# A change to a kernel

A Trainium2 kernel in raw Bass. Each change is traced through the code before it is run; then its result is given, and at the end why.

## The inputs

From the reference program:

~~~python
D_MODEL = 1024
BATCH = 1
SEQ = 1024
DEPTH = 1
MLA_HEADS = 8
QK_NOPE = 64
QK_ROPE = 32
V_HEAD = 64
Q_LORA = 384
KV_LORA = 256
ROPE_THETA = 10000.0
Q_BLOCK = 128
LRU_WIDTH = D_MODEL
LRU_BLOCKS = 8
LRU_BLOCK = LRU_WIDTH // LRU_BLOCKS
CONV_WIDTH = 4
LRU_C = 8.0
D_FF = 2816
FFN_RES_WEIGHT = 0.5
NORM_EPS = 1e-6
IN_SPLITS = (Q_LORA, KV_LORA, QK_ROPE, LRU_WIDTH, LRU_WIDTH, D_MODEL, D_MODEL)
D_IN = Q_LORA + KV_LORA + QK_ROPE + 2 * LRU_WIDTH + 2 * D_MODEL
kernel_name = 'hybrid_mla_rglru_macaron_sandwich'
~~~

The reference program's inputs, by name, type and shape:

~~~text
x: float32 [1, 1024, 1024]
positions: int32 [1, 1024]
ffn1_pre_g: float32 [1, 1024]
ffn1_w_gate: float32 [1, 1024, 2816]
ffn1_w_up: float32 [1, 1024, 2816]
ffn1_w_down: float32 [1, 2816, 1024]
ffn1_post_g: float32 [1, 1024]
mix_pre_g: float32 [1, 1024]
w_in: float32 [1, 1024, 4768]
q_norm_g: float32 [1, 384]
w_uq: float32 [1, 384, 768]
kv_norm_g: float32 [1, 256]
w_ukv: float32 [1, 256, 1024]
w_o_mla: float32 [1, 512, 1024]
conv_w: float32 [1, 4, 1024]
conv_b: float32 [1, 1024]
w_rg: float32 [1, 8, 128, 128]
b_rg: float32 [1, 8, 128]
w_ig: float32 [1, 8, 128, 128]
b_ig: float32 [1, 8, 128]
lru_lambda: float32 [1, 1024]
w_o_lru: float32 [1, 1024, 1024]
w_out: float32 [1, 1024, 1024]
mix_post_g: float32 [1, 1024]
ffn2_pre_g: float32 [1, 1024]
ffn2_w_gate: float32 [1, 1024, 2816]
ffn2_w_up: float32 [1, 1024, 2816]
ffn2_w_down: float32 [1, 2816, 1024]
ffn2_post_g: float32 [1, 1024]
~~~

## The kernel

This version passes the check below. Parts that the changes do not touch are left out, as marked.

~~~python
from contextlib import ExitStack
import concourse.bass as bass
from concourse import mybir
F32 = mybir.dt.float32
F32R = mybir.dt.float32r
I32 = mybir.dt.int32
ALU = mybir.AluOpType
ACT = mybir.ActivationFunctionType
AX_X = mybir.AxisListType.X
P = 128
SEQ = 1024
D = 1024
DK = D // P
NT = SEQ // P
# ... lines 15 to 18 left out
QK = NOPE + ROPE
# ... lines 20 to 23 left out
class Core:
# ... lines 25 to 27 left out
    def sem(self, name):
        s = self.sems.enter_context(self.nc.semaphore(name))
        self.round.append(s)
        return s
# ... lines 32 to 39 left out
    def keep(self, name, shape, dtype=F32):
        return self.ctx.enter_context(self.nc.sbuf_tensor(name, shape, dtype))
# ... lines 42 to 48 left out
def split_hi(nc, hi, src):
    return nc.scalar.activation(hi, src, ACT.Copy)
def split_lo(nc, lo, src, hi):
    return nc.vector.tensor_tensor(lo, src, as_f32(hi), ALU.subtract)
def down_tiles(pe, c, tile_wait, d_tile):
    for j in range(2 * NT):
        t, dh = j // 2, j % 2
        tile_wait(j)
        out = c.ps[:, 4 + j % 4, :]
        for i, slot in ((0, 2), (1, 0)):
            lhs = (c.h_hi[:, i, t * P:(t + 1) * P], c.h_lo[:, i, t * P:(t + 1) * P])
            rhs = tuple(w[:, slot, dh * HALF:(dh + 1) * HALF] for w in (c.w_hi, c.w_lo))
            last = mm3(pe, out, lhs, rhs, i == 0, i == 1)
        last.then_inc(d_tile, 1)
def ffn_hidden(c, tag, w_gate, w_up, w_down):
# ... lines 64 to 68 left out
    gate_in, up_in, down_in = c.sem(tag + "gate_in"), c.sem(tag + "up_in"), c.sem(tag + "down_in")
    w_hi_done, w_split = c.sem(tag + "w_hi_done"), c.sem(tag + "w_split")
    gate_done, up_done = c.sem(tag + "gate_done"), c.sem(tag + "up_done")
    silu_done, h_done = c.sem(tag + "silu_done"), c.sem(tag + "h_done")
    h_hi_done, h_split = c.sem(tag + "h_hi_done"), c.sem(tag + "h_split")
    d_tile = c.sem(tag + "d_tile")
    y_done = c.sem(tag + "y_done")
    with nc.Block() as block:
        @block.sync
        def _(sp):
            def load(raw, dram, b, signal):
                sp.dma_start(raw[:, :, :], dram[:, :, bass.ts(b, 2 * P)]).then_inc(signal, 16)
# ... lines 81 to 92 left out
        def raw_of(kind, i):
            if kind == "down":
# ... lines 95 to 98 left out
        def slot(w, kind, i):
            s = w[:, slot_of(kind, i), :]
            return s if kind == "down" else s.rearrange("p (k f) -> p k f", k=DK)
        @block.scalar
        def _(act):
            def hi(kind, i, pair, free):
                act.wait_ge({"gate": gate_in, "up": up_in, "down": down_in}[kind], 16 * (pair + 1))
                if free is not None:
# ... lines 107 to 116 left out
            def h_hi(b, f):
                for half in range(2):
                    act.wait_ge(h_done, 4 * b + 2 * f + half + 1)
                    if not isinstance(b, int) or b > 0:
                        act.wait_ge(d_tile, b * 16)
# ... lines 122 to 132 left out
            def body(b, last):
                hi("down", 0, b - 1, (up_done, b * 4))
                silu(b, 0)
                hi("down", 1, b - 1, (gate_done, b * 4 + 2))
                hi("gate", 1, b, (up_done, b * 4 + 2))
                h_hi(b, 0)
                hi("up", 1, b, (d_tile, b * 16))
                if not last:
                    hi("gate", 0, b + 1, (d_tile, b * 16))
# ... lines 142 to 148 left out
            hi("down", 0, PAIRS - 1, (up_done, 4 * PAIRS))
            hi("down", 1, PAIRS - 1, (gate_done, 4 * PAIRS - 2))
        @block.vector
        def _(dve):
# ... lines 153 to 155 left out
            def hidden(b, f):
                for half in range(2):
# ... lines 158 to 162 left out
                    nc.vector.tensor_tensor(c.h32[:, half, :], c.silu[:, half, :], c.ps[:, 4 * f + 2 + half, :],
                                            ALU.mult).then_inc(h_done, 1)
            def h_lo(b, f):
                for half in range(2):
                    dve.wait_ge(h_hi_done, 4 * b + 2 * f + half + 1)
                    cols = bass.ts(half, HALF)
                    split_lo(nc, c.h_lo[:, f, cols], c.h32[:, half, :], c.h_hi[:, f, cols]).then_inc(h_split, 1)
            nc.vector.memset(c.y[:, :, :], 0.0).then_inc(y_done, 1)
            lo("gate", 0, 0)
            lo("up", 0, 1)
            hidden(0, 0)
            lo("gate", 1, 2)
            h_lo(0, 0)
            lo("up", 1, 3)
            lo("gate", 0, 4)
            lo("up", 0, 5)
            hidden(0, 1)
            h_lo(0, 1)
            def body(b, last):
                lo("down", 0, b * 6)
                lo("down", 1, b * 6 + 1)
                hidden(b, 0)
                lo("gate", 1, b * 6 + 2)
                dve.wait_ge(y_done, b * 16 - 15)
                for j in range(2 * NT):
                    dve.wait_ge(d_tile, b * 16 + (j - 15))
                    ysl = c.y[:, j // 2, bass.ts(j % 2, HALF)]
                    nc.vector.tensor_tensor(ysl, c.ps[:, 4 + j % 4, :], ysl, ALU.add).then_inc(y_done, 1)
                h_lo(b, 0)
                lo("up", 1, b * 6 + 3)
                if not last:
                    lo("gate", 0, b * 6 + 4)
                    lo("up", 0, b * 6 + 5)
                hidden(b, 1)
                h_lo(b, 1)
            with dve.Fori(1, PAIRS - 1) as b:
                body(b, False)
            body(PAIRS - 1, True)
            lo("down", 0, PAIRS * 6 - 2)
            lo("down", 1, PAIRS * 6 - 1)
        @block.tensor
        def _(pe):
            def project(kind, i, done):
                s = slot_of(kind, i)
                for half in range(2):
                    bank = 4 * i + (2 if kind == "up" else 0) + half
                    for k in range(DK):
                        lhs = tuple(w[:, s, k * P:(k + 1) * P] for w in (c.w_hi, c.w_lo))
                        rhs = tuple(u[:, k, half * HALF:(half + 1) * HALF] for u in (c.u_hi, c.u_lo))
                        last = mm3(pe, c.ps[:, bank, :], lhs, rhs, k == 0, k == DK - 1)
                    last.then_inc(done, 1)
            def gate_up(b, i, n):
                pe.wait_ge(w_split, n + 1)
                if not isinstance(b, int) or b > 0:
                    if i == 0:
                        pe.wait_ge(silu_done, b * 4 - 2)
                    else:
                        pe.wait_ge(y_done, b * 16 - 1)
                project("gate", i, gate_done)
                pe.wait_ge(w_split, n + 2)
                if not isinstance(b, int) or b > 0:
                    if i == 0:
                        pe.wait_ge(h_done, b * 4 - 2)
                    else:
                        pe.wait_ge(y_done, b * 16 + 1)
                project("up", i, up_done)
            gate_up(0, 0, 0)
            gate_up(0, 1, 2)
            with pe.Fori(1, PAIRS) as b:
                gate_up(b, 0, b * 6 - 2)
                pe.wait_ge(w_split, b * 6 + 2)
                pe.wait_ge(h_split, b * 4)
                def tile_wait(j):
                    if j == 0:
                        pe.wait_ge(h_done, b * 4)
                    elif j >= 4:
                        pe.wait_ge(y_done, b * 16 + (j - 18))
                down_tiles(pe, c, tile_wait, d_tile)
                gate_up(b, 1, b * 6 + 2)
def norm_stage(c, tag, x_dram=None, down=False, post_gain=None, pre_gain=None, res_gain=1.0, store=None):
    nc = c.nc
# ... lines 244 to 251 stand in the diff
    with ExitStack() as own:
        def sb(name, shape):
            return own.enter_context(nc.sbuf_tensor(tag + name, shape, F32))
        gains = sb("gains", [P, 2, D])
        squares = sb("squares", [P, 2, D])
        sums = sb("sums", [P, 2, NT])
        means = sb("means", [P, 2, NT])
# ... lines 259 to 264 stand in the diff
                for t in range(NT):
                    sp.dma_start(c.res[:, t, :], x_dram[t * P:(t + 1) * P, :]).then_inc(x_in[t], 16)
                    if t == 0 and pre:
                        sp.dma_start(gains[:, 1, :], pre_gain.partition_broadcast(P)).then_inc(gain_in, 16)
            elif pre:
                sp.dma_start(gains[:, 1, :], pre_gain.partition_broadcast(P)).then_inc(gain_in, 16)
            if post:
                sp.dma_start(gains[:, 0, :], post_gain.partition_broadcast(P)).then_inc(gain_in, 16)
            if store is not None:
                for t in range(NT):
                    sp.wait_ge(res_done, t + 1)
                    sp.dma_start(store[t * P:(t + 1) * P, :], c.res[:, t, :]).then_inc(stored, 16)
# ... lines 277 to 311 stand in the diff
                    else:
# ... lines 313 to 322 stand in the diff
                    split_hi(nc, c.u_hi[:, :, t * P:(t + 1) * P],
                             c.ps[:, b:b + 2, :].rearrange("p b (k f) -> p (b k) f", k=4)).then_inc(u_hi_done, 1)
        @block.gpsimd
        def _(pool):
            nc.gpsimd.memset(expo[:, :], -0.5).then_inc(power, 1)
            pool.wait_ge(power, 1)
            if post:
                pool.wait_ge(gain_in, 16 * (1 + pre))
                nc.gpsimd.tensor_scalar(gains[:, 0, :], gains[:, 0, :], res_gain, 0.0, ALU.mult, ALU.add).then_inc(gain_half, 1)
                pool.wait_ge(gain_half, 1)
            def rstd_of(t, which, signal, out, n):
                pool.wait_ge(signal, t + 1)
                nc.gpsimd.tensor_scalar(means[:, which, t:t + 1], sums[:, which, t:t + 1], 1.0 / D, EPS, ALU.mult,
                                        ALU.add).then_inc(eps_done, 1)
                pool.wait_ge(eps_done, n)
# ... lines 338 to 375 stand in the diff
                    cols = slice(t * P, (t + 1) * P)
                    split_lo(nc, c.u_lo[:, :, cols], c.ps[:, b:b + 2, :].rearrange("p b (k f) -> p (b k) f", k=4),
                             c.u_hi[:, :, cols]).then_inc(u_split, 1)
def ffn_buffers(c, own, tag):
    def sb(name, shape, dtype=F32):
        return own.enter_context(c.nc.sbuf_tensor(tag + name, shape, dtype))
    c.y = sb("y", [P, NT, D])
    c.h_hi, c.h_lo = sb("h_hi", [P, 2, SEQ], F32R), sb("h_lo", [P, 2, SEQ], F32R)
    c.w_hi, c.w_lo = sb("w_hi", [P, 3, 1024], F32R), sb("w_lo", [P, 3, 1024], F32R)
def ffn_streams(c, own, tag):
    def sb(name, shape, dtype=F32):
        return own.enter_context(c.nc.sbuf_tensor(tag + name, shape, dtype))
    c.raw_gate, c.raw_up = sb("raw_gate", [P, DK, 2 * P]), sb("raw_up", [P, DK, 2 * P])
    c.raw_down = sb("raw_down", [P, 2, D])
    c.silu, c.h32 = sb("silu", [P, 2, HALF]), sb("h32", [P, 2, HALF])
ROW_CONV_W, ROW_CONV_B, ROW_B_RG, ROW_B_IG, ROW_LAMBDA, ROW_QG, ROW_KVG = 0, 32, 40, 48, 56, 64, 67
PARAM_ROWS = 69
LRU_C = 8.0
TWO_PI = 6.283185307179586
PI_IN = 3.1415925
TURN = (6.28125, 0.0019340515136718750, TWO_PI - 6.28125 - 0.0019340515136718750)
MAGIC = 1.5 * 2.0 ** 23
THETA = 10000.0
MASKED = -1e30
CONV = 4
def constants(c, a):
    nc = c.nc
    zeroed, made, rows_in, turned = c.sem("c_zeroed"), c.sem("c_made"), c.sem("c_rows_in"), c.sem("c_turned")
    chain, abs_done, exp_done, rated = c.sem("c_chain"), c.sem("c_abs"), c.sem("c_exp"), c.sem("c_rated")
    with ExitStack() as own:
        def sb(name, shape, dtype=F32):
            return own.enter_context(nc.sbuf_tensor("c_" + name, shape, dtype))
        rows = sb("rows", [P, P])
        z, e, s, s2, poly = (sb(n, [P, DK]) for n in ("z", "e", "s", "s2", "poly"))
        block = own.enter_context(nc.Block())
        @block.sync
        def _(sp):
            for row, n, src in ((ROW_CONV_W, CONV * DK, a["conv_w"][0].rearrange("k (c p) -> (k c) p", p=P)),
                                (ROW_CONV_B, DK, a["conv_b"][0].rearrange("(c p) -> c p", p=P)),
                                (ROW_B_RG, DK, a["b_rg"][0]), (ROW_B_IG, DK, a["b_ig"][0]),
                                (ROW_LAMBDA, DK, a["lru_lambda"][0].rearrange("(c p) -> c p", p=P)),
                                (ROW_QG, QC, a["q_norm_g"][0].rearrange("(c p) -> c p", p=P)),
                                (ROW_KVG, KC, a["kv_norm_g"][0].rearrange("(c p) -> c p", p=P))):
                sp.dma_start(rows[row:row + n, :], src).then_inc(rows_in, 16)
        @block.gpsimd
        def _(pool):
            nc.gpsimd.memset(c.ident[:, :], 0.0).then_inc(zeroed, 1)
            pool.wait_ge(zeroed, 1)
            nc.gpsimd.affine_select(out=c.ident[:, :], in_=c.ident[:, :], compare_op=ALU.not_equal, fill=1.0, base=0,
                                    pattern=[[-1, P]], channel_multiplier=1).then_inc(made, 1)
        @block.tensor
        def _(pe):
            pe.wait_ge(made, 1)
            pe.wait_ge(rows_in, 16 * 7)
            pe.transpose(c.ps[:, 0, 0:PARAM_ROWS], rows[0:PARAM_ROWS, :], c.ident[0:PARAM_ROWS, 0:PARAM_ROWS])\
                .then_inc(turned, 1)
        @block.vector
        def _(dve):
            n = 0
            def link(ins):
                nonlocal n
                n += 1
                ins.then_inc(chain, 1)
                dve.wait_ge(chain, n)
            dve.wait_ge(turned, 1)
            link(nc.vector.tensor_copy(c.params[:, :], c.ps[:, 0, 0:PARAM_ROWS]))
            lam = c.params[:, ROW_LAMBDA:ROW_LAMBDA + DK]
            nc.vector.scalar_tensor_tensor(out=z[:, :], in0=lam, scalar=-1.0, in1=lam, op0=ALU.mult, op1=ALU.max)\
                .then_inc(abs_done, 1)
            dve.wait_ge(exp_done, 1)
            link(nc.vector.tensor_scalar(s2[:, :], e[:, :], 2.0, None, ALU.add))
            link(nc.vector.reciprocal(s2[:, :], s2[:, :]))
            link(nc.vector.tensor_tensor(s[:, :], e[:, :], s2[:, :], ALU.mult))
            link(nc.vector.tensor_tensor(s2[:, :], s[:, :], s[:, :], ALU.mult))
            link(nc.vector.memset(poly[:, :], 1.0 / 19))
            for odd in (17, 15, 13, 11, 9, 7, 5, 3, 1):
                link(nc.vector.tensor_tensor(poly[:, :], poly[:, :], s2[:, :], ALU.mult))
                link(nc.vector.tensor_scalar(poly[:, :], poly[:, :], 1.0 / odd, None, ALU.add))
            link(nc.vector.tensor_tensor(poly[:, :], poly[:, :], s[:, :], ALU.mult))
            link(nc.vector.tensor_scalar(poly[:, :], poly[:, :], 2.0, None, ALU.mult))
            link(nc.vector.tensor_scalar(s[:, :], lam, -1.0, 0.0, ALU.mult, ALU.max))
            link(nc.vector.tensor_tensor(poly[:, :], poly[:, :], s[:, :], ALU.add))
            for i, rate in enumerate((-LRU_C, -2 * LRU_C, LRU_C)):
                nc.vector.tensor_scalar(c.rates[:, i, :], poly[:, :], rate, None, ALU.mult).then_inc(rated, 1)
        @block.scalar
        def _(act):
            act.wait_ge(abs_done, 1)
            nc.scalar.activation(e[:, :], z[:, :], ACT.Exp, scale=-1.0).then_inc(exp_done, 1)
def rope_tables(c, positions):
    nc = c.nc
    zeroed, made, pos_in, turned = c.sem("r_zeroed"), c.sem("r_made"), c.sem("r_pos_in"), c.sem("r_turned")
    chain, ang_done = c.sem("r_chain"), c.sem("r_ang")
    half = ROPE // 2
    with ExitStack() as own:
        def sb(name, shape, dtype=F32):
            return own.enter_context(nc.sbuf_tensor("r_" + name, shape, dtype))
        freq_rows = sb("freq_rows", [1, 2, P])
        one = sb("one", [1, 1])
        mask, ident = sb("mask", [P, P]), c.ident
# ... lines 475 to 495 left out
        def _(pe):
            pe.wait_ge(made, 3 + half)
            for i in range(2):
                pe.matmul(c.ps[:, i, 0:1], freq_rows[:, i, :], one[:, :], start=True, stop=True).then_inc(turned, 1)
        @block.vector
        def _(dve):
# ... lines 502 to 507 left out
            dve.wait_ge(turned, 2)
            nc.vector.tensor_copy(c.mask_r[:, :], mask[:, :])
            nc.vector.tensor_copy(c.ident_r[:, :], ident[:, :])
# ... lines 511 to 514 left out
            link(nc.vector.tensor_scalar(ang[:, :], ang[:, :], freq[:, 0:1], None, ALU.mult))
            link(nc.vector.tensor_scalar(turns[:, :], ang[:, :], 1.0 / TWO_PI, MAGIC, ALU.mult, ALU.add))
            link(nc.vector.tensor_scalar(turns[:, :], turns[:, :], -MAGIC, None, ALU.add))
            for part in TURN:
                link(nc.vector.scalar_tensor_tensor(out=ang[:, :], in0=turns[:, :], scalar=-part, in1=ang[:, :],
                                                    op0=ALU.mult, op1=ALU.add))
            link(nc.vector.tensor_scalar(ang[:, :], ang[:, :], freq[:, 1:2], None, ALU.add))
            link(nc.vector.tensor_scalar(turns[:, :], ang[:, :], TWO_PI / 2, -TWO_PI, ALU.is_gt, ALU.mult))
            link(nc.vector.tensor_tensor(ang[:, :], ang[:, :], turns[:, :], ALU.add))
# ... lines 524 to 528 left out
def latents(c, tag, w_in):
    nc = c.nc
    raw_in = [c.sem(f"{tag}raw_in{i}") for i in range(4)]
    w_hi_done, w_split, proj_done, squared, rs_done = (c.sem(tag + n) for n in ("w_hi_done", "w_split", "proj_done", "squared", "rs_done"))
    scaled, kr_zero, kr_done, turned, c_hi_done, c_split = (c.sem(tag + n) for n in ("scaled", "kr_zero", "kr_done", "turned", "c_hi_done", "c_split"))
    power, eps_done, chain, rope_hi = c.sem(tag + "power"), c.sem(tag + "eps_done"), c.sem(tag + "chain"), c.sem(tag + "rope_hi")
    with ExitStack() as own:
        def sb(name, shape, dtype=F32):
            return own.enter_context(nc.sbuf_tensor(tag + name, shape, dtype))
# ... lines 538 to 544 left out
        sums, means, rstd = sb("sums", [P, 2, NT]), sb("means", [P, 2, NT]), sb("rstd", [P, 2, NT])
# ... lines 546 to 557 left out
        def _(act):
# ... lines 559 to 562 left out
            for s in range(NT + 2):
                if s < NT:
# ... lines 565 to 570 left out
                    if s >= 2:
                        act.wait_ge(turned, s - 1)
                    act.wait_ge(rs_done, s + 1)
                    for g, (at, w) in enumerate(((0, Q_LORA), (Q_LORA, KV_LORA))):
                        nc.scalar.activation(lat[:, s % 2, at:at + w], proj(s)[:, at:at + w], ACT.Copy,
                                             scale=rstd[:, g, s:s + 1]).then_inc(scaled, 1)
                    at, half = Q_LORA + KV_LORA, ROPE // 2
                    for to, w, back in ((NOPE, ROPE, 0), (QK, half, half), (QK + half, half, 0)):
                        ins = nc.scalar.activation(kr[:, s % 2, to:to + w], proj(s)[:, at + back:at + back + w], ACT.Copy)
                    ins.then_inc(kr_done, 1)
                t = s - 1
                if 0 <= t < NT:
                    act.wait_ge(turned, t + 1)
                    cols = slice(t * P, (t + 1) * P)
                    for i in range(QC):
                        nc.scalar.activation(c.cq_hi[:, i, cols], c.ps[:, 4 + 2 * (t % 2), i * P:(i + 1) * P], ACT.Copy,
                                             scale=c.params[:, ROW_QG + i:ROW_QG + i + 1])
                    for i in range(KC):
                        last = nc.scalar.activation(c.ckv_hi[:, i, cols], c.ps[:, 5 + 2 * (t % 2), i * P:(i + 1) * P],
                                                    ACT.Copy, scale=c.params[:, ROW_KVG + i:ROW_KVG + i + 1])
# ... lines 591 to 594 left out
        def _(pool):
# ... lines 596 to 598 left out
            for t in range(NT):
                pool.wait_ge(squared, 2 * t + 2)
                for g in range(2):
                    nc.gpsimd.tensor_scalar(means[:, g, t:t + 1], sums[:, g, t:t + 1], 1.0 / widths[g], EPS, ALU.mult,
                                            ALU.add).then_inc(eps_done, 1)
                pool.wait_ge(eps_done, 2 * t + 2)
                for g in range(2):
                    last = nc.gpsimd.tensor_tensor(rstd[:, g, t:t + 1], means[:, g, t:t + 1], expo[:, :], ALU.pow)
                last.then_inc(rs_done, 1)
        @block.vector
        def _(dve):
# ... lines 610 to 613 left out
            for t in range(NT):
                dve.wait_ge(c_hi_done, t + 1)
                cols = slice(t * P, (t + 1) * P)
                for i in range(QC):
                    nc.vector.scalar_tensor_tensor(
                        out=c.cq_lo[:, i, cols], in0=c.ps[:, 4 + 2 * (t % 2), i * P:(i + 1) * P],
                        scalar=c.params[:, ROW_QG + i:ROW_QG + i + 1], in1=as_f32(c.cq_hi[:, i, cols]),
                        op0=ALU.mult, op1=ALU.subtract)
                for i in range(KC):
                    nc.vector.scalar_tensor_tensor(
                        out=c.ckv_lo[:, i, cols], in0=c.ps[:, 5 + 2 * (t % 2), i * P:(i + 1) * P],
                        scalar=c.params[:, ROW_KVG + i:ROW_KVG + i + 1], in1=as_f32(c.ckv_hi[:, i, cols]),
                        op0=ALU.mult, op1=ALU.subtract)
# ... lines 627 to 629 left out
            nc.vector.tensor_tensor(rot[NOPE:QK, :], kr_t[QK:P, :], c.trig[QK:P, :], ALU.mult).then_inc(chain, 1)
            nc.vector.tensor_tensor(kr_t[NOPE:QK, :], kr_t[NOPE:QK, :], c.trig[NOPE:QK, :], ALU.mult).then_inc(chain, 1)
            dve.wait_ge(chain, 2)
            nc.vector.tensor_tensor(rot[NOPE:QK, :], kr_t[NOPE:QK, :], rot[NOPE:QK, :], ALU.add).then_inc(chain, 1)
# ... lines 634 to 636 left out
        def _(pe):
            for s in range(NT + 1):
# ... lines 639 to 652 left out
                if 0 <= t < NT:
# ... lines 654 to 657 left out
                    for i in range(QC):
                        pe.transpose(c.ps[:, 4 + 2 * (t % 2), i * P:(i + 1) * P], lat[:, t % 2, i * P:(i + 1) * P], c.ident[:, :])
                    pe.transpose(c.ps[:, 4 + 2 * (t % 2), QC * P:(QC + 1) * P], kr[:, t % 2, :], c.ident[:, :])
                    for i in range(KC):
                        last = pe.transpose(c.ps[:, 5 + 2 * (t % 2), i * P:(i + 1) * P],
                                            lat[:, t % 2, (QC + i) * P:(QC + i + 1) * P], c.ident[:, :])
                    last.then_inc(turned, 1)
def values(c, tag, w_ukv):
    nc = c.nc
    raw_in, w_hi_done, w_split = c.sem(tag + "raw_in"), c.sem(tag + "w_hi_done"), c.sem(tag + "w_split")
    v_done = c.sem(tag + "v_done")
    with ExitStack() as own:
        def sb(name, dtype=F32):
            return own.enter_context(nc.sbuf_tensor(tag + name, [P, KC, HEADS, VH], dtype))
# ... lines 672 to 683 left out
        def _(act):
            act.wait_ge(raw_in, 16 * KC)
            split_hi(nc, w_hi[:, :, :, :], raw[:, :, :, :]).then_inc(w_hi_done, 1)
            for t in range(0, NT, 2):
                act.wait_ge(v_done, t + 1)
                nc.scalar.activation(c.v[:, t, :, :], out(t), ACT.Copy)
# ... lines 690 to 706 left out
def attention(c, tag, w_uq, w_ukv):
    nc = c.nc
    scale = float(QK) ** -0.5
# ... lines 710 to 714 left out
    S = {n: c.sem(tag + n) for n in names}
    with ExitStack() as own:
        def sb(name, shape, dtype=F32):
            return own.enter_context(nc.sbuf_tensor(tag + name, shape, dtype))
# ... lines 719 to 734 left out
        def heads(eng, body):
            for r in range(2):
                body(0, r, False)
            with eng.Fori(1, HEADS // 2 - 1) as g:
# ... lines 739 to 742 left out
        def turned(i):
# ... lines 744 to 757 left out
        def _(act):
# ... lines 759 to 779 left out
            def take(g, r, m):
                act.wait_ge(S["o_done"], g * 8 + (4 * r + m + 1))
                dst = c.o_t[r * VH:(r + 1) * VH, bass.ds(g, 1), 2 * m * P:(2 * m + 2) * P].rearrange("p o q -> p (o q)")
                nc.scalar.activation(dst, c.ps[0:VH, 2 + m % 2, 0:2 * P], ACT.Copy).then_inc(S["o_read"], 1)
# ... lines 784 to 788 left out
            def body(g, r, last):
                for s in range(NB + 1):
                    if s < NB:
# ... lines 792 to 795 left out
                        nc.scalar.activation(probs[:, s % 2, 0:w], two(4 + 2 * (s % 2))[:, 0:w], ACT.Exp, bias=neg[:, s:s + 1],
                                             scale=scale, accum_out=rs[:, s:s + 1]).then_inc(S["p_done"], 1)
# ... lines 798 to 804 left out
                    if i >= 0:
# ... lines 806 to 808 left out
                        split_hi(nc, pt_hi[:, 0:i + 1, i % 2, :], turned(i)).then_inc(S["pt_hi"], 1)
# ... lines 810 to 816 left out
        def _(pool):
            nc.gpsimd.memset(rot[QK:P, :], 0.0).then_inc(S["pad_zero"], 1)
            with pool.Fori(0, HEADS) as h:
                for hf in range(2):
                    cols = slice(hf * HALF, (hf + 1) * HALF)
                    pool.wait_ge(S["q_rot"], h * 4 + (2 * hf + 2))
                    nc.gpsimd.tensor_tensor(rot[NOPE:QK, cols], rot[NOPE:QK, cols], rot2[NOPE:QK, cols], ALU.add)\
                        .then_inc(S["q_sum"], 1)
        @block.vector
        def _(dve):
# ... lines 827 to 831 left out
            def project(g, r):
                for hf in range(2):
                    cols = slice(hf * HALF, (hf + 1) * HALF)
                    dve.wait_ge(S["q_done"], g * 4 + (2 * r + hf + 1))
                    nc.vector.tensor_tensor(rot2[NOPE:QK, cols], c.ps[QK:P, 4 + hf, :], c.trig[QK:P, cols], ALU.mult)\
                        .then_inc(S["q_rot"], 1)
                    nc.vector.tensor_tensor(rot[NOPE:QK, cols], c.ps[NOPE:QK, 4 + hf, :], c.trig[NOPE:QK, cols], ALU.mult)\
# ... lines 839 to 851 left out
            def body(g, r, last):
                for s in range(NB + 1):
                    if s < NB:
# ... lines 855 to 860 left out
                        nc.vector.tensor_scalar(neg[:, s:s + 1], mx[:, s:s + 1], -scale, None, ALU.mult)\
# ... lines 862 to 865 left out
                        nc.vector.tensor_scalar(probs[:, s % 2, 0:w], probs[:, s % 2, 0:w], inv[:, s:s + 1], None, ALU.mult)\
# ... lines 867 to 870 left out
                    if i >= 0:
                        dve.wait_ge(S["pt_hi"], g * 16 + (8 * r + i + 1))
                        split_lo(nc, pt_lo[:, 0:i + 1, i % 2, :], turned(i), pt_hi[:, 0:i + 1, i % 2, :]).then_inc(S["pt_split"], 1)
# ... lines 874 to 880 left out
        def _(pe):
            def project(g, r):
                pe.wait_ge(S["w_split"], g * 2 + (r + 1))
                for n, (weights, x, chunks, signal) in enumerate((
# ... lines 885 to 888 left out
                    for hf in range(2):
# ... lines 890 to 892 left out
                        last.then_inc(signal, 1)
            def turn(g, r, i):
                pe.wait_ge(S["norm_done"], g * 16 + (8 * r + i + 1))
                if i > 0 or later(g, r):
                    pe.wait_ge(S["pt_split"], g * 16 + (8 * r + i))
                for j in range(i + 1):
                    last = pe.transpose(c.ps[:, j // 4, (j % 4) * P:(j % 4 + 1) * P], probs[:, i % 2, j * P:(j + 1) * P],
                                        c.ident[:, :])
                last.then_inc(S["pt_done"], 1)
# ... lines 902 to 916 left out
            def body(g, r, last):
                for s in range(NB + 1):
# ... lines 919 to 937 left out
                    if s >= 1:
                        turn(g, r, s - 1)
            heads(pe, body)
            product(HEADS // 2 - 1, 1, 3)
def split_heads(c):
    nc = c.nc
    hi_done = c.sem("heads_hi_done")
# ... lines 945 to 954 left out
def gated(c, tag, gate_w, branch_w, x, chunks, store=None, addend=None, merged=None):
# ... lines 956 to 958 left out
    S = {n: c.sem(tag + n) for n in names}
    with ExitStack() as own:
        def sb(name, shape, dtype=F32):
            return own.enter_context(nc.sbuf_tensor(tag + name, shape, dtype))
# ... lines 963 to 966 left out
        if addend is not None:
# ... lines 968 to 971 left out
        def looped(eng, body):
            body(0, False)
            with eng.Fori(1, DK - 1) as d:
# ... lines 975 to 979 left out
        def _(sp):
            def load(d):
# ... lines 982 to 985 left out
                if addend is not None:
# ... lines 987 to 994 left out
            def body(d, last):
                if not last:
                    load(d + 1)
                if store is not None:
                    save(d)
            looped(sp, body)
            if store is not None:
# ... lines 1002 to 1024 left out
        def _(dve):
# ... lines 1026 to 1033 left out
            def body(d, last):
                if not last:
                    lo(d + 1)
                for hf in range(2):
                    dve.wait_ge(S["sig_done"], d * 2 + (hf + 1))
                    dve.wait_ge(S["branch_done"], d * 2 + (hf + 1))
                    if later(d) and store is not None:
                        dve.wait_ge(S["stored"], d * 16)
                    if later(d) and store is None:
                        dve.wait_ge(S["add_done"], d * 2 + (hf - 1))
                    nc.vector.tensor_tensor(prod[:, hf, :], sig[:, hf, :], c.ps[:, 2 + hf, :], ALU.mult)\
# ... lines 1045 to 1048 left out
        if addend is not None:
            @block.gpsimd
            def _(pool):
                def body(d, last):
                    pool.wait_ge(S["add_in"], d * 16 + 16)
                    for hf in range(2):
                        pool.wait_ge(S["prod_done"], d * 2 + (hf + 1))
                        dst = merged[:, bass.ds(d, 1), hf * HALF:(hf + 1) * HALF].rearrange("p o f -> p (o f)")
                        nc.gpsimd.tensor_tensor(dst, prod[:, hf, :], other[:, hf, :], ALU.add).then_inc(S["add_done"], 1)
# ... lines 1058 to 1078 left out
def recurrence(c, tag, w_xb, w_yb, w_rg, w_ig):
    nc = c.nc
    names = ("x_in", "y_in", "gates_in", "w_hi_done", "w_split", "x_done", "y_done", "r_done", "i_done", "conv", "conv_done",
             "xc_hi", "xc_split", "gelu_done", "sig_r", "sig_i", "a_done", "tanh_done", "m_done", "root_done", "ix_done",
             "bx_done", "scan_done", "out_done", "out_hi", "out_split")
    S = {n: c.sem(tag + n) for n in names}
    with ExitStack() as own:
        def sb(name, shape, dtype=F32):
            return own.enter_context(nc.sbuf_tensor(tag + name, shape, dtype))
# ... lines 1088 to 1100 left out
        def looped(eng, body):
            body(0, False)
            with eng.Fori(1, DK - 1) as d:
# ... lines 1104 to 1106 left out
        def _(sp):
            vx, vy = (w.rearrange("(k p) f -> p k f", p=P) for w in (w_xb, w_yb))
            def load(d):
                for n, (key, signal) in enumerate((("x", "x_in"), ("y", "y_in"), ("g", "gates_in"))):
                    if later(d):
                        sp.wait_ge(S["w_split"], d * 3 + (n - 2))
                    if key == "g":
                        for i, w in enumerate((w_rg, w_ig)):
                            sp.dma_start(raw["g"][:, i, :], w[bass.ds(d, 1), :, :].rearrange("o i j -> (o i) j"))\
                                .then_inc(S[signal], 16)
                    else:
                        sp.dma_start(raw[key][:, :, :], (vx if key == "x" else vy)[:, :, bass.ts(d, P)]).then_inc(S[signal], 16)
# ... lines 1119 to 1124 left out
        def _(act):
            def hi(key, d):
                used = {"x": "x_done", "y": "y_done", "g": "i_done"}[key]
                arrived = {"x": "x_in", "y": "y_in", "g": "gates_in"}[key]
# ... lines 1129 to 1135 left out
            def body(d, last):
# ... lines 1137 to 1142 left out
                act.wait_ge(S["y_done"], d * 2 + 2)
# ... lines 1144 to 1157 left out
                nc.scalar.activation(a[:, :], r[:, :], ACT.Exp, scale=c.rates[:, 0, bass.ds(d, 1)])
                nc.scalar.activation(a2[:, :], r[:, :], ACT.Exp, scale=c.rates[:, 1, bass.ds(d, 1)]).then_inc(S["a_done"], 1)
                act.wait_ge(S["a_done"], d + 1)
                nc.scalar.activation(r[:, :], r[:, :], ACT.Tanh, scale=c.rates[:, 2, bass.ds(d, 1)]).then_inc(S["tanh_done"], 1)
# ... lines 1162 to 1167 left out
        def _(dve):
# ... lines 1169 to 1173 left out
            def body(d, last):
# ... lines 1175 to 1178 left out
                nc.vector.tensor_scalar(xc[:, :], two(0), col(ROW_CONV_W + taps * DK, d), col(ROW_CONV_B, d),
                                        ALU.mult, ALU.add).then_inc(S["conv"], 1)
                for k in range(taps):
                    back = taps - k
                    dve.wait_ge(S["conv"], d * taps + (k + 1))
                    nc.vector.scalar_tensor_tensor(
                        out=xc[:, back:SEQ], in0=two(0)[:, 0:SEQ - back], scalar=col(ROW_CONV_W + k * DK, d),
                        in1=xc[:, back:SEQ], op0=ALU.mult, op1=ALU.add).then_inc(S["conv_done" if k == taps - 1 else "conv"], 1)
# ... lines 1187 to 1192 left out
                nc.vector.scalar_tensor_tensor(out=r[:, :], in0=a2[:, :], scalar=1.0, in1=r[:, :], op0=ALU.add,
                                               op1=ALU.mult).then_inc(S["m_done"], 1)
# ... lines 1195 to 1197 left out
                nc.vector.tensor_tensor_scan(hid[:, :], a[:, :], bx[:, :], 0.0, ALU.mult, ALU.add).then_inc(S["scan_done"], 1)
# ... lines 1199 to 1204 left out
        def _(pool):
            def body(d, last):
                pool.wait_ge(S["sig_i"], d + 1)
                nc.gpsimd.tensor_tensor(bx[:, :], bx[:, :], xc[:, :], ALU.mult).then_inc(S["ix_done"], 1)
                pool.wait_ge(S["root_done"], d + 1)
                pool.wait_ge(S["ix_done"], d + 1)
                nc.gpsimd.tensor_tensor(bx[:, :], bx[:, :], r[:, :], ALU.mult).then_inc(S["bx_done"], 1)
                pool.wait_ge(S["scan_done"], d + 1)
                pool.wait_ge(S["gelu_done"], d + 1)
                nc.gpsimd.tensor_tensor(gate_y[:, :], hid[:, :], gate_y[:, :], ALU.mult).then_inc(S["out_done"], 1)
            looped(pool, body)
        @block.tensor
        def _(pe):
            def body(d, last):
                for n, (key, signal, free) in enumerate((("x", "x_done", "conv_done"), ("y", "y_done", "gelu_done"))):
# ... lines 1220 to 1222 left out
                    for hf in range(2):
# ... lines 1224 to 1226 left out
                        ins.then_inc(S[signal], 1)
                pe.wait_ge(S["w_split"], d * 3 + 3)
                pe.wait_ge(S["xc_split"], d + 1)
                for i, (signal, free) in enumerate((("r_done", "sig_r"), ("i_done", "sig_i"))):
                    if later(d):
                        pe.wait_ge(S[free], d + 0)
                    for hf in range(2):
                        cols = slice(hf * HALF, (hf + 1) * HALF)
                        mm3(pe, c.ps[:, 4 + 2 * i + hf, :], (w_hi["g"][:, i, :], w_lo["g"][:, i, :]),
                            (xc_hi[:, cols], xc_lo[:, cols]), True, True).then_inc(S[signal], 1)
            looped(pe, body)
def out_projection(c, tag, w_out, merged):
    nc = c.nc
    raw_in = [c.sem(f"{tag}raw_in{i}") for i in range(2)]
    names = ("m_hi", "m_split", "w_hi_done", "w_split", "w_used", "y_act", "y_dve")
    S = {n: c.sem(tag + n) for n in names}
    with ExitStack() as own:
        def sb(name, shape, dtype=F32):
            return own.enter_context(nc.sbuf_tensor(tag + name, shape, dtype))
# ... lines 1246 to 1249 left out
        def evacuate(eng, th):
            eng.wait_ge(S["w_used"], DK * (th + 1))
            for tt in range(4):
                if eng is nc.scalar:
                    nc.scalar.activation(c.y[:, 4 * th + tt, 0:HALF], c.ps[:, 2 * tt, :], ACT.Copy).then_inc(S["y_act"], 1)
# ... lines 1255 to 1300 left out
def hybrid_layer(nc, a, out):
    h1 = nc.dram_tensor("h1_scratch", [SEQ, D], F32, kind="Internal").ap()
    mixed = nc.dram_tensor("mixed_scratch", [D, SEQ], F32, kind="Internal").ap()
    with ExitStack() as ctx:
        c = Core(nc, ctx)
        c.ident = c.keep("ident", [P, P])
        c.params, c.rates = c.keep("params", [P, PARAM_ROWS]), c.keep("rates", [P, 3, DK])
        c.ps = ctx.enter_context(nc.psum_tensor("ps", [P, 8, HALF], F32))
        c.u_hi, c.u_lo = c.keep("u_hi", [P, DK, SEQ], F32R), c.keep("u_lo", [P, DK, SEQ], F32R)
        constants(c, a)
        with ExitStack() as own:
            c.res = own.enter_context(nc.sbuf_tensor("f1_res", [P, NT, D], F32))
            ffn_buffers(c, own, "f1_")
            norm_stage(c, "in_", x_dram=a["x"][0], pre_gain=a["ffn1_pre_g"][0])
# ... lines 1315 to 1317 left out
            norm_stage(c, "mid1_", down=True, post_gain=a["ffn1_post_g"][0], res_gain=0.5,
# ... lines 1319 to 1323 left out
        with ExitStack() as own:
            def sb(name, shape, dtype=F32):
                return own.enter_context(nc.sbuf_tensor(name, shape, dtype))
            with ExitStack() as att:
                def sb2(name, shape, dtype=F32):
                    return att.enter_context(nc.sbuf_tensor(name, shape, dtype))
# ... lines 1330 to 1355 left out
        with ffn:
            own = ffn
            c.res = own.enter_context(nc.sbuf_tensor("f3_res", [P, NT, D], F32))
            norm_stage(c, "mid2_", x_dram=h1, post_gain=a["mix_post_g"][0], pre_gain=a["ffn2_pre_g"][0])
# ... lines 1360 to 1362 left out
            norm_stage(c, "end_", down=True, post_gain=a["ffn2_post_g"][0], res_gain=0.5, store=out[0])
# ... lines 1364 to 1381 left out
~~~

## The check

Each version is built for the chip and then run in the instruction-level simulator with its race detector on. The run must end, and the outputs must be finite and agree with the reference within bounds. A version can fail by a data race, a semaphore race, a deadlock, NaN or inf, wrong values, a read of memory that it has not written, or a refusal by the build. The simulator fills memory that was never written with NaN and refuses most reads of bytes that still belong to an earlier tile. The race detector takes semaphore waits and drains, with what follows from them, as order. Queue order serves between TensorE's matmuls and transposes, except in the row-tile case below; on another engine it does not order a compute instruction's write after an earlier compute instruction's read, whatever the distance. It also counts as data races, when nothing orders them, two engines on one PSUM bank and 32-partition quadrant, reads included; two matmuls from different row tiles of one tiling mode into one bank and quadrant; and two Pool instructions in which different Q7 cores both read or both write the same 16 partitions, the cores being counted from each operand's start partition. A wait on an engine's compute instruction covers its earlier compute instructions. Most reads of SBUF or PSUM bytes last written under another tensor's name are refused, padding included.

## Change 1, to the kernel above

~~~diff
--- before.py
+++ after.py
@@ -244,8 +244,8 @@
     gain_in = c.sem(tag + "gain_in")
     x_in = [c.sem(f"{tag}x_in{t}") for t in range(NT if x_dram is not None else 0)]
     d_tile, y_done = c.sem(tag + "d_tile"), c.sem(tag + "y_done")
-    sq_y, rs_y, scaled_y, gained_y, res_done = (c.sem(tag + n) for n in ("sq_y", "rs_y", "scaled_y", "gained_y", "res_done"))
-    sq_r, rs_r, scaled_r, gained_r = (c.sem(tag + n) for n in ("sq_r", "rs_r", "scaled_r", "gained_r"))
+    sq_y, rs_y, gained_y, res_done = (c.sem(tag + n) for n in ("sq_y", "rs_y", "gained_y", "res_done"))
+    sq_r, rs_r, gained_r = (c.sem(tag + n) for n in ("sq_r", "rs_r", "gained_r"))
     turned, u_hi_done, u_split, stored = (c.sem(tag + n) for n in ("turned", "u_hi_done", "u_split", "stored"))
     power, eps_done, gain_half = c.sem(tag + "power"), c.sem(tag + "eps_done"), c.sem(tag + "gain_half")
     post, pre = post_gain is not None, pre_gain is not None
@@ -259,6 +259,14 @@
         rstd = sb("rstd", [P, 2, NT])
         expo = sb("expo", [P, 1])
         block = own.enter_context(nc.Block())
+        def gained(src, which, t, signal):
+            nc.vector.scalar_tensor_tensor(out=c.y[:, t, :], in0=src, scalar=rstd[:, which, t:t + 1],
+                                           in1=gains[:, which, :], op0=ALU.mult, op1=ALU.mult).then_inc(signal, 1)
+        def add(eng, t):
+            eng.wait_ge(gained_y, t + 1)
+            if x_dram is not None:
+                eng.wait_ge(x_in[t], 16)
+            eng.tensor_tensor(c.res[:, t, :], c.res[:, t, :], c.y[:, t, :], ALU.add).then_inc(res_done, 1)
         @block.sync
         def _(sp):
             if x_dram is not None:
@@ -277,35 +285,37 @@
                 sp.wait_ge(stored, 16 * NT)
         @block.tensor
         def _(pe):
+            def turn(t):
+                pe.wait_ge(gained_r, t + 1)
+                if t >= 2:
+                    pe.wait_ge(u_split, t - 1)
+                b = 2 * (t % 2)
+                for k in range(DK):
+                    last = pe.transpose(c.ps[:, b + k // 4, (k % 4) * P:(k % 4 + 1) * P],
+                                        c.y[:, t, k * P:(k + 1) * P], c.ident[:, :])
+                last.then_inc(turned, 1)
+            def between(j):
+                if pre and j % 2 == 0 and j >= 10:
+                    turn(j // 2 - 5)
+                if j >= 4:
+                    pe.wait_ge(y_done, j - 3)
             if down:
-                down_tiles(pe, c, lambda j: pe.wait_ge(y_done, j - 3) if j >= 4 else None, d_tile)
+                down_tiles(pe, c, between, d_tile)
             if pre:
-                for t in range(NT):
-                    pe.wait_ge(gained_r, t + 1)
-                    if t >= 2:
-                        pe.wait_ge(u_split, t - 1)
-                    b = 2 * (t % 2)
-                    for k in range(DK):
-                        last = pe.transpose(c.ps[:, b + k // 4, (k % 4) * P:(k % 4 + 1) * P],
-                                            c.y[:, t, k * P:(k + 1) * P], c.ident[:, :])
-                    last.then_inc(turned, 1)
+                for t in range(NT - 5 if down else 0, NT):
+                    turn(t)
         @block.scalar
         def _(act):
             def square(t, src, which, signal):
                 if t > 0:
                     act.wait_ge(signal, t)
                 nc.scalar.activation(squares[:, which, :], src, ACT.Square, accum_out=sums[:, which, t:t + 1]).then_inc(signal, 1)
-            for s in range(NT + 6):
+            for s in range(NT + 4):
                 if post and s < NT:
                     if down:
                         act.wait_ge(y_done, 2 * s + 2)
                     square(s, c.y[:, s, :], 0, sq_y)
-                t = s - 1
-                if post and 0 <= t < NT:
-                    act.wait_ge(rs_y, t + 1)
-                    act.wait_ge(sq_y, t + 1)
-                    nc.scalar.activation(c.y[:, t, :], c.y[:, t, :], ACT.Copy, scale=rstd[:, 0, t:t + 1]).then_inc(scaled_y, 1)
-                t = s - 3
+                t = s - 2
                 if pre and 0 <= t < NT:
                     if post:
                         act.wait_ge(res_done, t + 1)
@@ -313,10 +323,6 @@
                         act.wait_ge(x_in[t], 16)
                     square(t, c.res[:, t, :], 1, sq_r)
                 t = s - 4
-                if pre and 0 <= t < NT:
-                    act.wait_ge(rs_r, t + 1)
-                    nc.scalar.activation(c.y[:, t, :], c.res[:, t, :], ACT.Copy, scale=rstd[:, 1, t:t + 1]).then_inc(scaled_r, 1)
-                t = s - 6
                 if pre and 0 <= t < NT:
                     act.wait_ge(turned, t + 1)
                     b = 2 * (t % 2)
@@ -338,38 +344,40 @@
                 nc.gpsimd.tensor_tensor(rstd[:, which, t:t + 1], means[:, which, t:t + 1], expo[:, :], ALU.pow)\
                     .then_inc(out, 1)
             n = 0
-            for s in range(NT + 5):
+            for s in range(NT + 3):
                 if post and s < NT:
                     n += 1
                     rstd_of(s, 0, sq_y, rs_y, n)
                 t = s - 1
-                if post and 0 <= t < NT:
-                    pool.wait_ge(scaled_y, t + 1)
-                    nc.gpsimd.tensor_tensor(c.y[:, t, :], c.y[:, t, :], gains[:, 0, :], ALU.mult).then_inc(gained_y, 1)
-                t = s - 3
+                if post and pre and 0 <= t < NT:
+                    add(pool, t)
+                t = s - 2
                 if pre and 0 <= t < NT:
                     n += 1
                     rstd_of(t, 1, sq_r, rs_r, n)
-                t = s - 4
-                if pre and 0 <= t < NT:
-                    pool.wait_ge(scaled_r, t + 1)
-                    pool.wait_ge(gain_in, 16 * (1 + post))
-                    nc.gpsimd.tensor_tensor(c.y[:, t, :], c.y[:, t, :], gains[:, 1, :], ALU.mult).then_inc(gained_r, 1)
         @block.vector
         def _(dve):
-            for s in range(NT + 8):
+            for s in range(NT + 5):
                 if down and s < NT:
                     for j in (2 * s, 2 * s + 1):
                         dve.wait_ge(d_tile, j + 1)
                         ysl = c.y[:, s, (j % 2) * HALF:(j % 2 + 1) * HALF]
                         nc.vector.tensor_tensor(ysl, c.ps[:, 4 + j % 4, :], ysl, ALU.add).then_inc(y_done, 1)
-                t = s - 2
+                t = s - 1
                 if post and 0 <= t < NT:
-                    dve.wait_ge(gained_y, t + 1)
-                    if x_dram is not None:
-                        dve.wait_ge(x_in[t], 16)
-                    nc.vector.tensor_tensor(c.res[:, t, :], c.res[:, t, :], c.y[:, t, :], ALU.add).then_inc(res_done, 1)
-                t = s - 6
+                    dve.wait_ge(rs_y, t + 1)
+                    if t == 0:
+                        dve.wait_ge(gain_half, 1)
+                    gained(c.y[:, t, :], 0, t, gained_y)
+                    if not pre:
+                        add(dve, t)
+                t = s - 3
+                if pre and 0 <= t < NT:
+                    dve.wait_ge(rs_r, t + 1)
+                    if t == 0:
+                        dve.wait_ge(gain_in, 16 * (1 + post))
+                    gained(c.res[:, t, :], 1, t, gained_r)
+                t = s - 4
                 if pre and 0 <= t < NT:
                     dve.wait_ge(u_hi_done, t + 1)
                     b = 2 * (t % 2)
~~~

### Trace

1. Hunks in order.
 - Semaphores `scaled_y` and `scaled_r` go.
 - Helpers `gained` (one fused multiply on vector, `y[t]` from `src`, `rstd`, `gains`) and `add` (`res[t] += y[t]`, any engine) appear.
 - PE: `turn` and `between` put transposes (banks 0-3) among the down tiles (banks 4-7).
 - ACT: loses both scaling activations; range is NT+4; lags are 2 for the res square and 4 for `u_hi`.
 - Pool: loses both gain multiplies, gains `add` when post and pre; range is NT+3.
 - DVE: range is NT+5; `gained` at lags 1 and 3, `add` when not pre, `u_lo` at lag 4.

2. Uses of the removed names. The waits on `scaled_y` and `scaled_r` stood in the pool loop, and those lines are removed with them. Modes visible: `in_` (pre, x_dram), `mid1_` (down, post), `mid2_` (x_dram, post, pre), `end_` (down, post, store). The rest of the `mid1_` call is left out, so both pre and no pre are considered.

3. Ranges. ACT at lag 4 reaches t=7 at s=11, the last trip of range(12). Pool at lag 2 reaches t=7 at s=9 of range(11). DVE at lag 4 reaches t=7 at s=11 of range(13). PE with down: j=10, 12, 14 give `turn(0)`, `turn(1)`, `turn(2)`; then range(3, 8) gives 3 to 7. Each tile is turned once and in order.

4. Can `turn(0)` before tile 10 hang? It needs `gained_r` 1, from DVE s=3. DVE s=3 first adds tiles 6 and 7 (`d_tile` 8), already issued since tiles 0 to 9 precede. Tile 9 needs `y_done` 6, reached at DVE s=2. `gained_r` 1 also needs `rs_r` 1, pool s=2: `rstd_of(2, 0)` needs `sq_y` 3 (ACT s=2, `y_done` 6), `add(pool, 1)` needs `gained_y` 2 (DVE s=2), then `sq_r` 1 (ACT s=2) needs `res_done` 1, from pool s=1 with `gained_y` 1 (DVE s=1). No cycle is formed.

5. Middle and later turns. `turn(1)` at j=12 needs `gained_r` 2, from DVE s=4, which needs tiles 8 and 9; both are issued. In that trip `gained_r` comes before `u_lo(0)`, which needs `u_hi_done` 1 from ACT s=4, needing `turned` 1 and `y_done` 10; DVE made the latter at the head of s=4. `turn(2)` at j=14 needs `gained_r` 3 (DVE s=5, tiles 10 and 11, issued after `turn(0)`) and `u_split` 1 (DVE s=4). DVE s=5 also waits on `u_hi_done` 2, so on `turn(1)`, already issued. DVE s=6 needs tiles 12 and 13, issued before `turn(2)`; its `u_lo(2)` needs `turn(2)`. DVE s=7 needs tiles 14 and 15, issued after `turn(2)` with `y_done` 11 and 12 from s=5. `turn(3)` then needs `gained_r` 4 from s=6. The last, `turn(7)`, needs `gained_r` 8 from s=10 and `u_split` 6 from s=9. The order holds throughout.

6. Steady trips without down. DVE s waits on `rs_r` s-2, made by pool s-1; that needs ACT s-1's res square, which stands before ACT's `u_hi`. ACT s needs `res_done` s-1 from pool s-1, which needs `gained_y` s-1 from DVE s-1. Every dependency points at an earlier trip or an earlier line.

7. Does a bank conflict arise now that transposes and down tiles overlap? `b = 2 * (t % 2)` gives banks 0,1 or 2,3; `4 + j % 4` gives 4 to 7. The Trainium skill's PSUM page forbids two engines in one bank and quadrant. For banks 0-3: PE writes, ACT reads after `turned`, DVE reads after `u_hi_done`, PE rewrites after `u_split` t-1. Banks 4-7 keep `y_done` j-3. `turn` is called inside `tile_wait`, before the tile's first matmul, and lies in other banks, so no accumulation group loses its bits.

8. In-place write of `y[t]` by `gained(c.y[:, t, :], 0, ...)`. DVE must see its own adds and ACT's square must have finished reading. Chain: `y_done` 2t+2, ACT square, `sq_y`, pool `rstd_of`, `rs_y`, then `dve.wait_ge(rs_y, t + 1)`. That covers both. Without down, `y` was written by an earlier block, while the square's read is still covered by `sq_y`.

9. Second write of `y[t]` by `gained(c.res...)`. Earlier accesses are DVE's fused multiply and pool's `add` read. Pool's `add` waits `gained_y`, increments `res_done`; ACT's square waits `res_done` and gives `sq_r`; pool gives `rs_r`; DVE waits it. So the overwrite follows the read, and the read of `res` follows pool's write. In `in_` the chain starts at `x_in[t]` instead, and `y[t]` is written whole before PE reads it after `gained_r`.

10. Is the gains row ready? Row 0: pool scales it by `res_gain`, with `gain_half` 1; DVE waits for that at t=0. Row 1: DVE waits `gain_in` 16*(1+post), the full total of the DMAs, 32 or 16, so no partial completion can meet it. Later t follow in DVE's order behind those waits.

11. `res_done` incrementers. With post and pre only pool adds; with post alone only DVE adds. The condition `if not pre` is exclusive with pool's. Sync's store wait t+1 sees one in-order source. In `end_`, `add(dve, t)` waits `gained_y` t+1 directly, so the read after its own write is covered. In `mid2_` `add` waits `x_in[t]` before touching `res`.

12. Operand rules. `scalar_tensor_tensor` has two SBUF fp32 inputs, both starting at partition 0, and a `[P, 1]` fp32 scalar: the same quadrant, so the Trainium skill's VectorE hang condition is not met. Pool's `add` touches SBUF only. All pool instructions start at partition 0, hence each core keeps its own 16 partitions. ACT's `squares` scratch still waits on its own signal before reuse, and `sums`, `means`, `rstd` use distinct columns.

13. Values. Before: `y*rstd` on ACT then times gain on pool; now `(y*rstd)*gain` in one instruction, on fp32. The residual add is the same sum. No buffer was added, so space is unchanged.

14. Weighing. No deadlock, unordered access or wrong operand follows from the printed lines. The riskiest new access is DVE's overwrite of `y[t]` after pool's `add` read, closed by `dve.wait_ge(rs_r, t + 1)` through `res_done` and `sq_r`. Next is the interleaved `turn`, closed by the tile counts in steps 4 and 5. The forecast is that the version passes.

Verdict before the run: it passes the check (chance of passing: 91 in 100).

### Result

The version passed the check.

## Why change 1 passed

A near version deadlocked:

~~~text
DeadlockException: Deadlock detected!
simulate(): machine quiescent with 65 timeline(s) still parked — deadlock:
  core 0 I-1389: parked on SemWait { wait: SyncWait { sync_type: semaphore, id: 152, ant_name: Some("mid1_res_done"), wait_mode: sem_ge_imm, wait_value: Some(5), wait_reg: None }, receive_overhead_ns: 0 }
  core 0 I-1494: parked on SemWait { wait: SyncWait { sync_type: semaphore, id: 148, ant_name: Some("mid1_y_done"), wait_mode: sem_ge_imm, wait_value: Some(11), wait_reg: None }, receive_overhead_ns: 29 }
~~~

From that version to this one:

~~~diff
--- before.py
+++ after.py
@@ -286,16 +286,23 @@
         @block.tensor
         def _(pe):
+            def turn(t):
+                pe.wait_ge(gained_r, t + 1)
+                if t >= 2:
+                    pe.wait_ge(u_split, t - 1)
+                b = 2 * (t % 2)
+                for k in range(DK):
+                    last = pe.transpose(c.ps[:, b + k // 4, (k % 4) * P:(k % 4 + 1) * P],
+                                        c.y[:, t, k * P:(k + 1) * P], c.ident[:, :])
+                last.then_inc(turned, 1)
+            def between(j):
+                if pre and j % 2 == 0 and j >= 10:
+                    turn(j // 2 - 5)
+                if j >= 4:
+                    pe.wait_ge(y_done, j - 3)
             if down:
-                down_tiles(pe, c, lambda j: pe.wait_ge(y_done, j - 3) if j >= 4 else None, d_tile)
+                down_tiles(pe, c, between, d_tile)
             if pre:
-                for t in range(NT):
-                    pe.wait_ge(gained_r, t + 1)
-                    if t >= 2:
-                        pe.wait_ge(u_split, t - 1)
-                    b = 2 * (t % 2)
-                    for k in range(DK):
-                        last = pe.transpose(c.ps[:, b + k // 4, (k % 4) * P:(k % 4 + 1) * P],
-                                            c.y[:, t, k * P:(k + 1) * P], c.ident[:, :])
-                    last.then_inc(turned, 1)
+                for t in range(NT - 5 if down else 0, NT):
+                    turn(t)
         @block.scalar
         def _(act):
~~~

The most fragile place is the ring between PE and vector in a stage with down tiles and pre. Vector now reaches `dve.wait_ge(u_hi_done, t + 1)` at trip 4, having added ten tiles. That wait needs `turned` 1, so it needs the first transpose group. Tile 14 needs `y_done` 11, which vector can only give at trip 5.

The near version issued all 16 tiles before any transpose. Its message has `mid1_y_done` parked at 11, which is `j - 3` for j = 14 (likely PE). `mid1_res_done` parked at 5 fits the store wait `sp.wait_ge(res_done, t + 1)` at t = 4 (likely sync): pool's `add(3)` is done, while `add(4)` stands behind `rstd_of(5, 0)`, which needs `sq_y` 6. By the code, ACT cannot give that, since it waits for `turned` 1 in trip 4, and the additions of tiles 10 and 11 are missing too.

`between` prevents this: `turn(0)` is issued before tile 10 and `turn(1)` before tile 12, so vector passes `u_lo(0)` and makes `y_done` 11 and 12 at trip 5. `turn(2)` before tile 14 needs `gained_r` 3 and `u_split` 1, both available from tiles already issued. The kernel before the change kept `u_lo` at `t = s - 6`, so vector had 14 additions behind it before its first `u_hi_done` wait, and the last tile needs only 12.

The deciding rule comes from the code: engines wait in program order, and the counts form a cycle or do not.

The trace in hindsight. Steps 4 and 5 decided it: they count `turn(0)`, `turn(1)` and `turn(2)` against the tiles issued and the `y_done` values, and the recount agrees, including `y_done` 11 and 12 from trip 5. Step 14 ranks the overwrite of `y[t]` first and the interleaving second; the near version shows the interleaving was the tighter place. Step 2 left open whether the `mid1_` call has pre, since part of it is left out. The message settles that likely: the near version's only differing lines matter only with pre, and a parked `mid1_res_done` at 5 also fits a store there. The pass settles the simulator run only; a chip run is not run.

To carry over. When a software pipeline's lag on one engine is shortened, count how many buffer-freeing increments that engine makes before its first wait on another engine's later phase. Compare that count with what the other engine needs to reach that phase.
